# A change to a kernel

A Trainium2 kernel in Tile for eight cores. Each change is traced through the code before it is run; then its result is given, and at the end why.

## The reference

~~~python
import jax, jax.numpy as jnp
from jax import lax
import numpy as np
D_MODEL = 1024
BATCH = 1
SEQ = 1024
DEPTH = 2
N_A = DEPTH // 2
N_B = DEPTH - N_A
N_META = 16
A_EXPAND = 128
A_HEADS = D_MODEL // A_EXPAND
A_DV = D_MODEL // A_HEADS
A_CHUNK = 64
B_HEADS = 16
B_HDIM = D_MODEL // B_HEADS
Q_BLOCK = 128
FG_BIAS_INIT = 2.0
D_FF = ((8 * D_MODEL // 3 + 63) // 64) * 64
CONV_W = 3
EPS = 1e-6
kernel_name = "yoco_hgrn2_fox_hybrid"
def rmsnorm(x, g):
    xf = x.astype(jnp.float32)
    y = xf * lax.rsqrt(jnp.mean(xf * xf, axis=-1, keepdims=True) + EPS)
    return (y * g.astype(jnp.float32)).astype(x.dtype)
def causal_dwconv(u, w):
    C = u.shape[-1]
    return lax.conv_general_dilated(
        u, w[:, None, :].astype(u.dtype), window_strides=(1,),
        padding=[(CONV_W - 1, 0)], dimension_numbers=("NWC", "WIO", "NWC"),
        feature_group_count=C)
def conv_ffn(x, w_up, conv_w, w_down):
    u = causal_dwconv(x @ w_up, conv_w)
    gate, val = jnp.split(u, 2, axis=-1)
    return (jax.nn.silu(gate) * val) @ w_down
def gla_chunks(q, k, v, logf, s0):
    b = jnp.cumsum(logf, axis=3)
    b_last = b[..., -1:, :]
    q_in = q * jnp.exp(b)
    k_in = k * jnp.exp(-b)
    k_out = k * jnp.exp(b_last - b)
    C = q.shape[3]
    causal = jnp.tril(jnp.ones((C, C), dtype=bool))
    attn = jnp.where(causal, jnp.einsum("bhnck,bhnsk->bhncs", q_in, k_in), 0.0)
    o_intra = jnp.einsum("bhncs,bhnsv->bhncv", attn, v)
    dS = jnp.einsum("bhnck,bhncv->bhnkv", k_out, v)
    decay = jnp.exp(b_last[..., 0, :])
    def step(S, inp):
        d, ds = inp
        return d[..., :, None] * S + ds, S
    S_fin, S_in = lax.scan(step, s0, (jnp.moveaxis(decay, 2, 0), jnp.moveaxis(dS, 2, 0)))
    S_in = jnp.moveaxis(S_in, 0, 2)
    o_inter = jnp.einsum("bhnck,bhnkv->bhncv", q_in, S_in)
    return o_intra + o_inter, S_fin
def hgrn2_mixer(x, w_in, lb, head_gain, w_out):
    Bsz, T, _ = x.shape
    q, f_pre, i, g = jnp.split(x @ w_in, 4, axis=-1)
    f = lb + (1.0 - lb) * jax.nn.sigmoid(f_pre.astype(jnp.float32))
    logf = jnp.log(f)
    k = 1.0 - f
    def heads(t):
        return t.astype(jnp.float32).reshape(Bsz, T, A_HEADS, -1).transpose(0, 2, 1, 3)
    qh, kh, vh, lh = heads(q), heads(k), heads(i), heads(logf)
    def meta_part(t):
        return t[:, :, :N_META][:, :, None]
    def real_part(t):
        return t[:, :, N_META:].reshape(Bsz, A_HEADS, -1, A_CHUNK, t.shape[-1])
    s0 = jnp.zeros((Bsz, A_HEADS, A_EXPAND, A_DV), jnp.float32)
    o_meta, s_meta = gla_chunks(meta_part(qh), meta_part(kh), meta_part(vh), meta_part(lh), s0)
    o_real, _ = gla_chunks(real_part(qh), real_part(kh), real_part(vh), real_part(lh), s_meta)
    o = jnp.concatenate([o_meta.reshape(Bsz, A_HEADS, N_META, A_DV),
                         o_real.reshape(Bsz, A_HEADS, T - N_META, A_DV)], axis=2)
    o = o.transpose(0, 2, 1, 3)
    o = o * lax.rsqrt(jnp.mean(o * o, axis=-1, keepdims=True) + EPS)
    o = o * head_gain.astype(jnp.float32).reshape(A_HEADS, A_DV)
    o = o.reshape(Bsz, T, D_MODEL).astype(x.dtype) * jax.nn.silu(g)
    return o @ w_out
def shared_kv(h, kv_norm, kv_w, fg_b):
    Bsz, T, _ = h.shape
    proj = rmsnorm(h, kv_norm) @ kv_w
    k = proj[..., :D_MODEL].reshape(Bsz, T, B_HEADS, B_HDIM).transpose(0, 2, 1, 3)
    v = proj[..., D_MODEL:2 * D_MODEL].reshape(Bsz, T, B_HEADS, B_HDIM).transpose(0, 2, 1, 3)
    zf = proj[..., 2 * D_MODEL:].astype(jnp.float32) + fg_b.astype(jnp.float32)
    c = jnp.cumsum(jax.nn.log_sigmoid(zf), axis=1).transpose(0, 2, 1)
    return k, v, c
def fox_mixer(x, w_q, w_out, k, v, c):
    Bsz, T, _ = x.shape
    q = (x @ w_q).reshape(Bsz, T, B_HEADS, B_HDIM).transpose(0, 2, 1, 3)
    scale = 1.0 / np.sqrt(B_HDIM).astype(np.float32)
    bounds = [(0, N_META)] + [(N_META + n * Q_BLOCK, N_META + (n + 1) * Q_BLOCK)
                              for n in range((T - N_META) // Q_BLOCK)]
    outs = []
    for s, e in bounds:
        logits = jnp.einsum("bhqd,bhkd->bhqk", q[:, :, s:e], k[:, :, :e]).astype(jnp.float32) * scale
        logits = logits + (c[:, :, s:e, None] - c[:, :, None, :e])
        mask = jnp.arange(s, e)[:, None] >= jnp.arange(e)[None, :]
        p = jax.nn.softmax(jnp.where(mask, logits, -1e30), axis=-1)
        outs.append(jnp.einsum("bhqk,bhkd->bhqd", p.astype(v.dtype), v[:, :, :e]))
    o = jnp.concatenate(outs, axis=2).transpose(0, 2, 1, 3).reshape(Bsz, T, D_MODEL)
    return o @ w_out
def setup_float32(seed: int = 0) -> dict:
    key = jax.random.key(0)
    ks = jax.random.split(key, 16)
    D = D_MODEL
    def nrm(k, shape, scale):
        return jax.random.normal(k, shape, jnp.float32) * scale
    return {
        "x": nrm(ks[0], (BATCH, SEQ, D), 1.0),
        "meta_tokens": nrm(ks[1], (N_META, D), 1.0),
        "norm_gains": 1.0 + nrm(ks[2], (DEPTH, 4, D), 0.05),
        "a_w_in": nrm(ks[3], (N_A, D, 4 * D), D ** -0.5),
        "a_lb_logits": nrm(ks[4], (N_A + 1, D), 0.1),
        "a_head_norm": 1.0 + nrm(ks[5], (N_A, D), 0.05),
        "a_w_out": nrm(ks[6], (N_A, D, D), D ** -0.5),
        "kv_norm": 1.0 + nrm(ks[7], (D,), 0.05),
        "kv_w": nrm(ks[8], (D, 2 * D + B_HEADS), D ** -0.5),
        "fg_b": FG_BIAS_INIT + nrm(ks[9], (B_HEADS,), 0.1),
        "b_w_q": nrm(ks[10], (N_B, D, D), D ** -0.5),
        "b_w_out": nrm(ks[11], (N_B, D, D), D ** -0.5),
        "ffn_w_up": nrm(ks[12], (DEPTH, D, 2 * D_FF), D ** -0.5),
        "ffn_conv": nrm(ks[13], (DEPTH, CONV_W, 2 * D_FF), CONV_W ** -0.5),
        "ffn_w_down": nrm(ks[14], (DEPTH, D_FF, D), D_FF ** -0.5),
    }
def reference_float32(x, meta_tokens, norm_gains, a_w_in, a_lb_logits, a_head_norm, a_w_out,
              kv_norm, kv_w, fg_b, b_w_q, b_w_out, ffn_w_up, ffn_conv, ffn_w_down):
    Bsz = x.shape[0]
    meta = jnp.broadcast_to(meta_tokens[None].astype(x.dtype), (Bsz, N_META, D_MODEL))
    h = jnp.concatenate([meta, x], axis=1)
    lb_all = jnp.cumsum(jax.nn.softmax(a_lb_logits.astype(jnp.float32), axis=0), axis=0)
    k_sh = v_sh = c_sh = None
    for l in range(DEPTH):
        g = norm_gains[l]
        hn = rmsnorm(h, g[0])
        if l < N_A:
            mix = hgrn2_mixer(hn, a_w_in[l], lb_all[l], a_head_norm[l], a_w_out[l])
        else:
            if l == N_A:
                k_sh, v_sh, c_sh = shared_kv(h, kv_norm, kv_w, fg_b)
            j = l - N_A
            mix = fox_mixer(hn, b_w_q[j], b_w_out[j], k_sh, v_sh, c_sh)
        h = h + rmsnorm(mix, g[1])
        ff = conv_ffn(rmsnorm(h, g[2]), ffn_w_up[l], ffn_conv[l], ffn_w_down[l])
        h = h + rmsnorm(ff, g[3])
    return h[:, N_META:]
_drawn_inputs = setup_float32
def setup_float32(seed=0):
    import zlib
    import numpy as np
    out = dict(_drawn_inputs(seed))
    spreads = {}
    factors = {}
    for name, (base, spread) in spreads.items():
        noise = np.random.default_rng([zlib.crc32(name.encode()), seed]).standard_normal(out[name].shape)
        drawn = base * np.exp(spread * noise) if base else spread * noise
        out[name] = __import__('jax').numpy.asarray(drawn.astype(out[name].dtype))
    for name, factor in factors.items():
        out[name] = (out[name] * factor).astype(out[name].dtype)
    return out
def setup_inputs():
    return {k: jnp.asarray(v).astype(jnp.bfloat16) for k, v in setup_float32(0).items()}
def reference(**inputs):
    out = reference_float32(**{k: v.astype(jnp.float32) for k, v in inputs.items()})
    return jax.tree.map(lambda v: v.astype(jnp.bfloat16), out)
~~~

## The kernel

This version passes the check below. Parts that the changes do not touch are left out, as marked.

~~~python
from concourse import mybir
import concourse.bass as bass
AF = mybir.ActivationFunctionType
OP = mybir.AluOpType
BF = mybir.dt.bfloat16
F32 = mybir.dt.float32
GROUPS = [list(range(8))]
EPS = 1e-6
NEG = -1e30
MT = (128, 128, 88)
NTOK = (66, 64)
OFF = (2, 0)
def input_shard_spec():
    c8 = ("core_a", "core_b", "hbm")
    return {
        "meta_tokens": (c8, None),
        "a_lb_logits": (None, c8),
        "a_head_norm": (None, c8),
        "fg_b": (c8,),
        "b_w_q": (None, None, c8),
    }
def kernel(tc, ins, outs):
    nc = tc.nc
    V, S, P, T, SY = nc.vector, nc.scalar, nc.gpsimd, nc.tensor, nc.sync
    out = outs[0]
    pid = nc.sync.partition_id()
    import contextlib
    es = contextlib.ExitStack()
    with es:
        cst = es.enter_context(tc.sbuf_pool(name="cst", bufs=1))
        wts = es.enter_context(tc.sbuf_pool(name="wts", bufs=1))
        act = es.enter_context(tc.sbuf_pool(name="act", bufs=1))
        wk = es.enter_context(tc.sbuf_pool(name="wk", bufs=2))
# ... lines 34 to 36 left out
        def big():
            return pbig.tile([128, 1024], F32, name="big", tag="big")
        def mixp():
            return pmix.tile([128, 1024], F32, name="mix", tag="mix")
        def sm():
            return psm.tile([128, 512], F32, name="sm", tag="sm")
        def smb():
            return psm.tile([128, 1024], BF, name="smb", tag="sm")
        def wf(n=528, bufs=6):
            return wk.tile([128, n], F32, name="wf", tag="wf%d" % n, bufs=bufs)
        def wb(n=528, bufs=8):
            return wk.tile([128, n], BF, name="wb", tag="wb%d" % n, bufs=bufs)
        xr = []
        for w in range(2):
            t = wk.tile([128, 1024], BF, name="xr%d" % w, tag="scr", bufs=2)
            if w == 0:
                SY.dma_start(out=t[0:2, :], in_=ins["meta_tokens"][:, :])
            SY.dma_start(out=t[OFF[w]:NTOK[w], :], in_=ins["x"][0, bass.ds(pid * 64 + 512 * w, 64), :])
            xr.append(t)
        rows = cst.tile([128, 128], BF, name="rows")
        V.memset(rows[:], 0.0)
        SY.dma_start(out=rows[0:64, :], in_=ins["norm_gains"][:, :, :].rearrange("l i (k c) -> (l i k) c", c=128))
        SY.dma_start(out=rows[64:72, :], in_=ins["kv_norm"][:].rearrange("(k c) -> k c", c=128))
        SY.dma_start(out=rows[72:74, :], in_=ins["a_lb_logits"][:, :])
        SY.dma_start(out=rows[74:75, :], in_=ins["a_head_norm"][:, :])
        for half in range(2):
            for j in range(3):
                r0 = 75 + half * 18 + j * 6
                SY.dma_start(
                    out=rows[r0:r0 + 6, 0:MT[j]],
                    in_=ins["ffn_conv"][:, :, bass.ds(pid * 344 + (2752 * half + 128 * j), MT[j])].rearrange("l c n -> (l c) n"),
                )
        fgb = cst.tile([128, 2], BF, name="fgb")
        SY.dma_start(out=fgb[:], in_=ins["fg_b"][:].partition_broadcast(128))
        def load_cols(dst, src2d, c0, n):
            SY.dma_start(out=dst, in_=src2d[:, bass.ds(c0, n)].rearrange("(k p) n -> p k n", p=128))
        w_in = wts.tile([128, 8, 512], BF, name="w_in", tag="w_qkv")
        for j in (1, 3, 0, 2):
            load_cols(w_in[:, :, j * 128:(j + 1) * 128], ins["a_w_in"][0], pid * 128 + 1024 * j, 128)
        def load_wo(name, src):
            t = wts.tile([128, 8, 1024], BF, name=name, tag="w_o")
            for q in range(4):
                SY.dma_start(out=t[:, 2 * q:2 * q + 2, :], in_=src[256 * q:256 * q + 256, :].rearrange("(k p) n -> p k n", p=128))
            return t
        def load_up(l):
            t = wts.tile([128, 8, 688], BF, name="w_up%d" % l, tag="w_up")
            for half in range(2):
                load_cols(t[:, :, 344 * half:344 * half + 344], ins["ffn_w_up"][l], pid * 344 + 2752 * half, 344)
            return t
        def load_down(l):
            t = wts.tile([128, 8, 3, 1024], BF, name="w_dn%d" % l, tag="w_dn")
            src = ins["ffn_w_down"][l].rearrange("(s q) n -> q s n", q=344)
            for j in range(3):
                for hh in range(4):
                    SY.dma_start(out=t[0:MT[j], 2 * hh:2 * hh + 2, j, :], in_=src[128 * j:128 * j + MT[j], 2 * hh:2 * hh + 2, :])
            return t
        onesB = cst.tile([128, 128], BF, name="onesB")
        V.memset(onesB[:], 1.0)
        onesF = cst.tile([128, 128], F32, name="onesF")
        V.memset(onesF[:], 1.0)
        identF = cst.tile([128, 128], F32, name="identF")
        P.affine_select(out=identF[:], in_=onesF[:], pattern=[[-1, 128]], compare_op=OP.is_equal, fill=0.0, base=0, channel_multiplier=1)
        identB = cst.tile([128, 128], BF, name="identB")
        V.tensor_copy(out=identB[:], in_=identF[:])
        nhalf = cst.tile([128, 1], F32, name="nhalf")
        V.memset(nhalf[:], -0.5)
        epsc = cst.tile([128, 1], F32, name="epsc")
        V.memset(epsc[:], EPS)
        onec = cst.tile([128, 1], F32, name="onec")
        V.memset(onec[:], 1.0)
        maskA = cst.tile([128, 4, 128], BF, name="maskA")
        V.memset(maskA[:], 1.0)
        P.affine_select(out=maskA[:], in_=maskA[:], pattern=[[0, 4], [1, 128]], compare_op=OP.is_ge, fill=0.0, base=0, channel_multiplier=-1)
        V.memset(maskA[0:64, :, 64:128], 0.0)
        mscan = cst.tile([128, 528], F32, name="mscan")
        V.memset(mscan[:], 1.0)
        V.memset(mscan[:, 0:512].rearrange("p (c t) -> p c t", t=64)[:, :, 0:1], 0.0)
        V.memset(mscan[:, 512:513], 0.0)
        triU = cst.tile([128, 128], F32, name="triU")
        P.affine_select(out=triU[:], in_=onesF[:], pattern=[[1, 128]], compare_op=OP.is_ge, fill=0.0, base=0, channel_multiplier=-1)
        IS = cst.tile([128, 2, 128], BF, name="IS")
        mS = cst.tile([128, 2, 128], BF, name="mS")
        mT = cst.tile([128, 2, 128], BF, name="mT")
        V.memset(mS[:], 0.0)
        V.memset(mT[:], 0.0)
        for h in range(2):
            for e in range(2):
                sl = slice(64 * h, 64 * h + 64)
                V.tensor_copy(out=IS[sl, e, :], in_=identF[64 * e:64 * e + 64, :])
                P.affine_select(out=mS[sl, e, :], in_=mS[sl, e, :], pattern=[[-1, 128]], compare_op=OP.is_ge, fill=NEG, base=64 * e, channel_multiplier=1)
                P.affine_select(out=mT[sl, e, :], in_=mT[sl, e, :], pattern=[[1, 128]], compare_op=OP.is_ge, fill=NEG, base=-64 * e, channel_multiplier=-1)
        ps = smb()
        T.transpose(ps[:, 0:128], rows[:], identB[:])
        cols = cst.tile([128, 128], F32, name="cols")
        V.tensor_copy(out=cols[:], in_=ps[:, 0:128])
        def gcol(l, i, k):
            r = (l * 4 + i) * 8 + k
            return cols[:, r:r + 1]
        def convcol(l, tap, half, j):
            r = 75 + half * 18 + j * 6 + l * 3 + tap
            return cols[:MT[j], r:r + 1]
        V.tensor_scalar(out=cols[:, 93:111], in0=cols[:, 93:111], scalar1=0.5, scalar2=None, op0=OP.mult)
        lbt = cst.tile([128, 8], F32, name="lbt")
        V.tensor_tensor(out=lbt[:, 0:1], in0=cols[:, 72:73], in1=cols[:, 73:74], op=OP.subtract)
        S.activation(out=lbt[:, 1:2], in_=lbt[:, 0:1], func=AF.Tanh, scale=0.5)
        V.tensor_scalar(out=lbt[:, 2:3], in0=lbt[:, 1:2], scalar1=-0.25, scalar2=0.25, op0=OP.mult, op1=OP.add)
        V.tensor_scalar(out=lbt[:, 3:4], in0=lbt[:, 2:3], scalar1=-1.0, scalar2=None, op0=OP.mult)
        V.tensor_scalar(out=lbt[:, 4:5], in0=lbt[:, 2:3], scalar1=-1.0, scalar2=1.0, op0=OP.mult, op1=OP.add)
        V.tensor_scalar(out=lbt[:, 5:6], in0=cols[:, 74:75], scalar1=0.5, scalar2=None, op0=OP.mult)
        c1, c1n, c1m, hg = lbt[:, 2:3], lbt[:, 3:4], lbt[:, 4:5], lbt[:, 5:6]
        fgf = cst.tile([128, 2], F32, name="fgf")
        V.tensor_copy(out=fgf[:], in_=fgb[:])
        h = [act.tile([128, 8, NTOK[w]], F32, name="h%d" % w) for w in range(2)]
        xa = [act.tile([128, 8, 8, NTOK[w]], BF, name="xa%d" % w, tag="xa%d" % w) for w in range(2)]
        oS = [act.tile([128, 8, NTOK[w]], BF, name="oS%d" % w) for w in range(2)]
        oR = [act.tile([128, 8, NTOK[w]], BF, name="oR%d" % w) for w in range(2)]
        fS = [act.tile([128, 8, 3, NTOK[w]], BF, name="fS%d" % w) for w in range(2)]
        fR = [act.tile([128, 8, 3, NTOK[w]], BF, name="fR%d" % w) for w in range(2)]
        for w in range(2):
            P.memset(fS[w][:], 0.0)
        S_f = [act.tile([128, 128], F32, name="S_f%d" % i) for i in range(2)]
        V.memset(S_f[0][:], 0.0)
        def gather(dst, src, pat, w):
            with tc.collective(replica_groups=GROUPS, shared_outs=[dst], sems=1, stream="w%d" % w) as cc:
                (recv,) = cc.sems
                inc = cc.remote_dma_broadcast_einops(dst, src, remote_sem=recv, repeat=pat)
                cc.wait_inc(recv, inc, acquire=[dst])
        def alltoall(dst, src, pat, w):
            with tc.collective(replica_groups=GROUPS, shared_outs=[dst], sems=1, stream="w%d" % w) as cc:
                (recv,) = cc.sems
                inc = cc.remote_dma_broadcast_einops(dst, src, remote_sem=recv, rearrange=pat)
                cc.wait_inc(recv, inc, acquire=[dst])
        def rstd_bc(sq, n):
            p1 = sm()
            for k in range(8):
                T.matmul(p1[:n, 0:1], lhsT=sq[:, k, :], rhs=onesB[:, 0:1], start=(k == 0), stop=(k == 7))
            ms = wk.tile([128, 2], F32, name="ms", tag="ms", bufs=4)
            V.tensor_scalar(out=ms[:n, 0:1], in0=p1[:n, 0:1], scalar1=1.0 / 1024, scalar2=EPS, op0=OP.mult, op1=OP.add)
            P.tensor_tensor(out=ms[:n, 1:2], in0=ms[:n, 0:1], in1=nhalf[:n, :], op=OP.pow)
            p2 = sm()
            T.matmul(p2[:, 0:n], lhsT=ms[:n, 1:2].to_broadcast([n, 128]), rhs=identF[:n, 0:n], start=True, stop=True)
            return p2
        def kbc(p2, n):
            return p2[:, 0:n].unsqueeze(1).to_broadcast([128, 8, n])
        def norm_send_(w):
            n = NTOK[w]
            sq = wk.tile([128, 8, 66], BF, name="sqn", tag="sqn")[:, :, 0:n]
            S.activation(out=sq, in_=h[w][:], func=AF.Square)
            p2 = rstd_bc(sq, n)
            xh = wk.tile([128, 528], BF, name="xh", tag="xh")[:, 0:8 * n].rearrange("p (k n) -> p k n", n=n)
            V.tensor_tensor(out=xh, in0=h[w][:], in1=kbc(p2, n), op=OP.mult)
            gather(xa[w][:], xh, "R p k f -> S p R k f", w)
        def post_norm(w, mp, l, i):
            n = NTOK[w]
            sq = wk.tile([128, 8, 66], BF, name="sqn", tag="sqn")[:, :, 0:n]
            mg = wk.tile([128, 8, 66], F32, name="mg", tag="mg", bufs=3)[:, :, 0:n]
            for b in range(2):
                S.activation(out=sq[:, 4 * b:4 * b + 4, :], in_=mp[:, 512 * b:512 * b + 4 * n].rearrange("p (k n) -> p k n", n=n), func=AF.Square)
            for k in range(8):
                c0 = 512 * (k // 4) + (k % 4) * n
                S.activation(out=mg[:, k, :], in_=mp[:, c0:c0 + n], func=AF.Copy, scale=gcol(l, i, k))
            p2 = rstd_bc(sq, n)
            V.tensor_tensor(out=mg, in0=mg, in1=kbc(p2, n), op=OP.mult)
            V.tensor_tensor(out=h[w][:], in0=h[w][:], in1=mg, op=OP.add)
        def real(ap3, w):
            return ap3[:, :, OFF[w]:OFF[w] + 64]
        def stage0_(w):
            n = NTOK[w]
            pt = smb()
            for k in range(8):
                T.transpose(pt[:, k * n:(k + 1) * n], xr[w][:n, k * 128:(k + 1) * 128], identB[:n, :n])
            V.tensor_copy(out=h[w][:], in_=pt[:, 0:8 * n].rearrange("p (k n) -> p k n", n=n))
            norm_send_(w)
        def fold(wt, n0, n1, g0):
            for k in range(8):
                V.tensor_scalar(out=wt[:, k, n0:n1], in0=wt[:, k, n0:n1], scalar1=cols[:, g0 + k:g0 + k + 1], scalar2=None, op0=OP.mult)
        def proj(w, wt, c0, m, pt):
            for k in range(8):
                T.matmul(pt[:m, 0:512], lhsT=wt[:, k, c0:c0 + m], rhs=xa[w][:, :, k, OFF[w]:OFF[w] + 64], start=(k == 0), stop=(k == 7))
                if w == 0:
                    T.matmul(pt[:m, 512:528], lhsT=wt[:, k, c0:c0 + m], rhs=xa[0][:, :, k, 0:2], start=(k == 0), stop=(k == 7))
        def natural(pv, offs, w, wt, a, b, off_m, xm):
            for j in range(4):
                for k in range(8):
                    for e in range(2):
                        T.matmul(pv[64 * e:64 * e + 64, offs[j]:offs[j] + b - a], lhsT=xa[w][:, 2 * j + e, k, OFF[w]:OFF[w] + 64], rhs=wt[:, k, a:b],
                                 start=(k == 0), stop=(k == 7), skip_group_check=True)
            if w == 0:
                for k in range(8):
                    T.matmul(pv[0:16, off_m:off_m + b - a], lhsT=xm[:, k, :], rhs=wt[:, k, a:b], start=(k == 0), stop=(k == 7), skip_group_check=True)
        def meta_cols():
            xm = wk.tile([128, 8, 16], BF, name="xm")
            V.tensor_copy(out=xm[:].rearrange("p k (r t) -> p k r t", t=2), in_=xa[0][:, :, :, 0:2].rearrange("p r k t -> p k r t"))
            return xm
        Sb = {}
        state = {"s": 0}
        def stageA_(w):
            W = 528 if w == 0 else 512
# ... lines 235 to 271 left out
            vn = wk.tile([128, 640], BF, name="vn", bufs=2)
# ... lines 273 to 280 left out
            kn = wk.tile([128, 640], BF, name="kn", bufs=2)
# ... lines 282 to 293 left out
            Sw = wk.tile([128, 9, 128], BF, name="Sw", bufs=2)
            def step(pd, c0, decay, slot):
                s_in, s_out = S_f[state["s"]], S_f[1 - state["s"]]
                V.scalar_tensor_tensor(out=s_out[:], in0=s_in[:], scalar=decay, in1=pd[:, c0:c0 + 128], op0=OP.mult, op1=OP.add)
                state["s"] = 1 - state["s"]
                if slot is not None:
                    P.tensor_copy(out=slot, in_=s_out[:])
# ... lines 301 to 342 left out
        def stageC_(w, wo, l):
            n = NTOK[w]
            mp = mixp()
            for m in range(8):
                c0 = 512 * (m // 4) + (m % 4) * n
                for r in range(8):
                    T.matmul(mp[:, c0:c0 + n], lhsT=wo[:, r, m * 128:(m + 1) * 128], rhs=oR[w][:, r, :], start=(r == 0), stop=(r == 7))
            post_norm(w, mp, l, 1)
            norm_send_(w)
        halo = {}
        def stageD_(w, wu, l):
            W = 528 if w == 0 else 512
            for j in range(3):
                m = MT[j]
                y = []
                for half in range(2):
                    pu = big()
                    proj(w, wu, 344 * half + 128 * j, m, pu)
                    a = [wk.tile([128, 530], BF, name="ct", tag="ct", bufs=7) for _ in range(3)]
                    for tap in (2, 1, 0):
                        sft = 2 - tap
                        cc = convcol(l, tap, half, j)
                        eng_dve = (tap == 0 and half == 0)
                        pieces = [(16 if w == 0 else 0, 0, 512)]
                        if w == 0:
                            pieces.append((0, 512, 16))
                        for (d0, s0, ln_) in pieces:
                            if eng_dve:
                                V.tensor_scalar(out=a[tap][:m, d0 + sft:d0 + sft + ln_], in0=pu[:m, s0:s0 + ln_], scalar1=cc, scalar2=None, op0=OP.mult)
                            else:
                                S.activation(out=a[tap][:m, d0 + sft:d0 + sft + ln_], in_=pu[:m, s0:s0 + ln_], func=AF.Copy, scale=cc)
                        if sft:
                            hk = (l, j, half, tap)
                            if w == 0:
                                V.memset(a[tap][:m, 0:sft], 0.0)
                                ht = act.tile([128, 2], BF, name="halo_%d_%d_%d" % (j, half, tap), tag="halo_%d_%d_%d" % (j, half, tap))
                                V.tensor_copy(out=ht[:m, 0:sft], in_=a[tap][:m, 528:528 + sft])
                                halo[hk] = ht
                            else:
                                V.tensor_copy(out=a[tap][:m, 0:sft], in_=halo[hk][:m, 0:sft])
                    yy = wb()
                    V.tensor_tensor(out=yy[:m, :W], in0=a[2][:m, :W], in1=a[1][:m, :W], op=OP.add)
                    V.tensor_tensor(out=yy[:m, :W], in0=yy[:m, :W], in1=a[0][:m, :W], op=OP.add)
                    y.append(yy)
                th = wb()
                S.activation(out=th[:m, :W], in_=y[0][:m, :W], func=AF.Tanh, scale=0.5)
                pr = wb()
                V.tensor_tensor(out=pr[:m, :W], in0=y[0][:m, :W], in1=y[1][:m, :W], op=OP.mult)
                r0 = 16 if w == 0 else 0
                V.scalar_tensor_tensor(out=fS[w][:m, :, j, OFF[w]:OFF[w] + 64], in0=th[:m, r0:r0 + 512].rearrange("p (r t) -> p r t", t=64), scalar=1.0,
                                       in1=pr[:m, r0:r0 + 512].rearrange("p (r t) -> p r t", t=64), op0=OP.add, op1=OP.mult)
                if w == 0:
                    V.scalar_tensor_tensor(out=fS[w][:m, :, j, 0:2], in0=th[:m, 0:16].rearrange("p (r t) -> p r t", t=2), scalar=1.0,
                                           in1=pr[:m, 0:16].rearrange("p (r t) -> p r t", t=2), op0=OP.add, op1=OP.mult)
            alltoall(fR[w][:], fS[w][:], "R p S j f -> S p R j f", w)
        def stageE_(w, wd, l):
            n = NTOK[w]
            mp = mixp()
            for m in range(8):
                c0 = 512 * (m // 4) + (m % 4) * n
                for r in range(8):
                    for j in range(3):
                        T.matmul(mp[:, c0:c0 + n], lhsT=wd[:MT[j], r, j, m * 128:(m + 1) * 128], rhs=fR[w][:MT[j], r, j, :], start=(r == 0 and j == 0), stop=(r == 7 and j == 2))
            post_norm(w, mp, l, 3)
        qT = [act.tile([128, 528], BF, name="qT%d" % w) for w in range(2)]
        kT = act.tile([128, 1040], BF, name="kT")
        va = act.tile([128, 9, 2, 128], BF, name="va")
        P.memset(va[:], 1.0)
        lsum = act.tile([128, 12, 2], F32, name="lsum")
        V.memset(lsum[:, 0, :], 0.0)
        negc = act.tile([128, 9, 2], F32, name="negc")
        ncb = act.tile([128, 2, 1040], F32, name="ncb")
        m4 = [act.tile([128, 128], BF, name="m4_%d" % i) for i in range(2)]
        for t in m4:
            V.memset(t[:], 0.0)
        shr = [act.tile([128, 528], BF, name="shr%d" % w) for w in range(2)]
        def stageF_(w):
            pq = big()
            proj(w, w_kvq, 0, 128, pq)
            W = 528 if w == 0 else 512
            S.activation(out=qT[w][:, :W], in_=pq[:, :W], func=AF.Copy, scale=0.125)
# ... lines 424 to 438 left out
            z = wk.tile([128, 5, 2], F32, name="z")
# ... lines 440 to 446 left out
            zn = wk.tile([128, 5, 2], F32, name="zn")
# ... lines 448 to 450 left out
            ez = wk.tile([128, 5, 2], F32, name="ez")
            S.activation(out=ez[:, :nt, :], in_=zn[:, :nt, :], func=AF.Exp)
            lz = wk.tile([128, 5, 2], F32, name="lz")
            S.activation(out=lz[:, :nt, :], in_=ez[:, :nt, :], func=AF.Ln, bias=onec[:])
            ls = wk.tile([128, 5, 2], F32, name="ls")
# ... lines 456 to 471 left out
            for hh in range(2):
# ... lines 473 to 475 left out
                for j in range(4):
                    T.matmul(pb[:, 128 * j:128 * j + 128], lhsT=negc[:, t0 + j, hh:hh + 1].to_broadcast([128, 128]), rhs=identF[:], start=True, stop=True)
                S.activation(out=ncb[:, hh, 16 + 512 * w:528 + 512 * w], in_=pb[:, 0:512], func=AF.Copy)
                if w == 0:
                    S.activation(out=ncb[:, hh, 0:16], in_=pb[:, 512:528], func=AF.Copy)
        mrow = cst.tile([128, 1], F32, name="mrow")
        V.memset(mrow[:], 0.0)
        V.memset(mrow[0:16, :], 1.0)
        def stageG_(w):
            hs = [slice(0, 64), slice(64, 128)]
            tiles = ([-1] if w == 0 else []) + list(range(4))
            for i in tiles:
# ... lines 488 to 491 left out
                mx = wk.tile([128, 2], F32, name="mx", bufs=4)
# ... lines 493 to 497 left out
                dn = 128 if i >= 0 else 16
                def dst(hh, a, b):
                    return pss[hh][:nq, a:b] if a < 1024 else ext[hh][:nq, 0:b - a]
                for hh in range(2):
# ... lines 502 to 509 left out
                for hh in range(2):
                    n1 = min(nk, 1024)
                    scr = wk.tile([128, 1024], BF, name="scr", tag="scr", bufs=2)
                    V.tensor_tensor_reduce(out=scr[:nq, 0:n1], in0=pss[hh][:nq, 0:n1], in1=ncb[:nq, hh, 0:n1], scale=1.0, scalar=NEG, op0=OP.add, op1=OP.max, accum_out=mx[:nq, hh:hh + 1])
                    if ext is not None:
                        mx2 = wk.tile([128, 2], F32, name="mx2", bufs=2)
# ... lines 516 to 524 left out
            for kt in kts:
# ... lines 526 to 530 left out
                pt2 = wk.tile([128, 2, 528], BF, name="pt2", tag="mg", bufs=3)
# ... lines 532 to 548 left out
                if pm is not None:
                    pmm = wk.tile([128, 2, 16], BF, name="pmm")
# ... lines 551 to 561 left out
            W = 528 if w == 0 else 512
# ... lines 563 to 570 left out
        def stageZ_(w):
            hb = wk.tile([128, 528], BF, name="hb", tag="xh")[:, 0:512].rearrange("p (k n) -> p k n", n=64)
# ... lines 573 to 577 left out
            ob = wk.tile([128, 528], BF, name="ob", tag="sqn")[:, 0:512]
            V.tensor_copy(out=ob, in_=pt[:, 0:512])
            og = act.tile([128, 8, 512], BF, name="og%d" % w, tag="xa%d" % w)
# ... lines 581 to 583 left out
        def sc(fn):
            def run(w, *a):
                with nc.named_scope("%s%d" % (fn.__name__, w)):
                    return fn(w, *a)
            return run
        stage0, stageA, stageC, stageD, stageE, stageF, stageG, stageZ, norm_send = [sc(f) for f in (stage0_, stageA_, stageC_, stageD_, stageE_, stageF_, stageG_, stageZ_, norm_send_)]
        stage0(0)
        stage0(1)
        fold(w_in, 0, 512, 0)
        wo = load_wo("w_out", ins["a_w_out"][0])
        wu = load_up(0)
        wd = load_down(0)
        stageA(0)
        fold(wu, 0, 688, 16)
        stageC(0, wo, 0)
        stageA(1)
        w_kvq = wts.tile([128, 8, 386], BF, name="w_kvq", tag="w_qkv2")
        SY.dma_start(out=w_kvq[:, :, 0:128], in_=ins["b_w_q"][0].rearrange("(k p) n -> p k n", p=128))
        load_cols(w_kvq[:, :, 128:256], ins["kv_w"], pid * 128, 128)
        load_cols(w_kvq[:, :, 256:384], ins["kv_w"], pid * 128 + 1024, 128)
        load_cols(w_kvq[:, :, 384:386], ins["kv_w"], pid * 2 + 2048, 2)
        stageD(0, wu, 0)
        stageC(1, wo, 0)
        wo = load_wo("b_w_out", ins["b_w_out"][0])
        fold(w_kvq, 0, 128, 32)
        fold(w_kvq, 128, 386, 64)
        stageE(0, wd, 0)
        norm_send(0)
        stageD(1, wu, 0)
        wu = load_up(1)
        fold(wu, 0, 688, 48)
        stageF(0)
        stageE(1, wd, 0)
        norm_send(1)
        wd = load_down(1)
        stageG(0)
        stageF(1)
        stageC(0, wo, 1)
        stageG(1)
        stageD(0, wu, 1)
        stageC(1, wo, 1)
        stageE(0, wd, 1)
# ... lines 626 to 630 left out
~~~

## The check

Each version is built for the chip and then run in the instruction-level simulator with its race detector on. The run must end, and the outputs must be finite and agree with the reference within bounds. A version can fail by a data race, a semaphore race, a deadlock, NaN or inf, wrong values, a read of memory that it has not written, or a refusal by the build. The simulator fills memory that was never written with NaN and refuses most reads of bytes that still belong to an earlier tile. Tile gives a tile its slot at its first write; tiles of one tag take their slots in the order in which the code first writes them, while other ready work may be reordered; a deadlock over slots is found when the kernel is built.

## Change 1, to the kernel above

~~~diff
--- before.py
+++ after.py
@@ -19,9 +19,18 @@
         "fg_b": (c8,),
         "b_w_q": (None, None, c8),
     }
+class PE:
+    def __init__(self, eng):
+        self.eng, self.last = eng, None
+    def matmul(self, *a, **k):
+        self.last = self.eng.matmul(*a, **k)
+        return self.last
+    def transpose(self, *a, **k):
+        self.last = self.eng.transpose(*a, **k)
+        return self.last
 def kernel(tc, ins, outs):
     nc = tc.nc
-    V, S, P, T, SY = nc.vector, nc.scalar, nc.gpsimd, nc.tensor, nc.sync
+    V, S, P, T, SY = nc.vector, nc.scalar, nc.gpsimd, PE(nc.tensor), nc.sync
     out = outs[0]
     pid = nc.sync.partition_id()
     import contextlib
@@ -50,46 +59,55 @@
         for w in range(2):
             t = wk.tile([128, 1024], BF, name="xr%d" % w, tag="scr", bufs=2)
             if w == 0:
-                SY.dma_start(out=t[0:2, :], in_=ins["meta_tokens"][:, :])
+                S.dma_start(out=t[0:2, :], in_=ins["meta_tokens"][:, :])
             SY.dma_start(out=t[OFF[w]:NTOK[w], :], in_=ins["x"][0, bass.ds(pid * 64 + 512 * w, 64), :])
             xr.append(t)
-        rows = cst.tile([128, 128], BF, name="rows")
-        V.memset(rows[:], 0.0)
-        SY.dma_start(out=rows[0:64, :], in_=ins["norm_gains"][:, :, :].rearrange("l i (k c) -> (l i k) c", c=128))
-        SY.dma_start(out=rows[64:72, :], in_=ins["kv_norm"][:].rearrange("(k c) -> k c", c=128))
-        SY.dma_start(out=rows[72:74, :], in_=ins["a_lb_logits"][:, :])
-        SY.dma_start(out=rows[74:75, :], in_=ins["a_head_norm"][:, :])
-        for half in range(2):
-            for j in range(3):
-                r0 = 75 + half * 18 + j * 6
-                SY.dma_start(
-                    out=rows[r0:r0 + 6, 0:MT[j]],
-                    in_=ins["ffn_conv"][:, :, bass.ds(pid * 344 + (2752 * half + 128 * j), MT[j])].rearrange("l c n -> (l c) n"),
-                )
-        fgb = cst.tile([128, 2], BF, name="fgb")
-        SY.dma_start(out=fgb[:], in_=ins["fg_b"][:].partition_broadcast(128))
+        pend = []
+        def pump(n):
+            for _ in range(min(n, len(pend))):
+                d = pend.pop(0)()
+                if T.last is not None:
+                    tc.add_manual_dep(d.ins, T.last.ins.name, mybir.DependencyInfo(mybir.DependencyClass.Sync, mybir.DependencyReason.DATA), reason="paced weight load")
         def load_cols(dst, src2d, c0, n):
-            SY.dma_start(out=dst, in_=src2d[:, bass.ds(c0, n)].rearrange("(k p) n -> p k n", p=128))
+            return SY.dma_start(out=dst, in_=src2d[:, bass.ds(c0, n)].rearrange("(k p) n -> p k n", p=128))
         w_in = wts.tile([128, 8, 512], BF, name="w_in", tag="w_qkv")
         for j in (1, 3, 0, 2):
             load_cols(w_in[:, :, j * 128:(j + 1) * 128], ins["a_w_in"][0], pid * 128 + 1024 * j, 128)
         def load_wo(name, src):
             t = wts.tile([128, 8, 1024], BF, name=name, tag="w_o")
             for q in range(4):
-                SY.dma_start(out=t[:, 2 * q:2 * q + 2, :], in_=src[256 * q:256 * q + 256, :].rearrange("(k p) n -> p k n", p=128))
+                pend.append(lambda q=q: SY.dma_start(out=t[:, 2 * q:2 * q + 2, :], in_=src[256 * q:256 * q + 256, :].rearrange("(k p) n -> p k n", p=128)))
             return t
         def load_up(l):
             t = wts.tile([128, 8, 688], BF, name="w_up%d" % l, tag="w_up")
             for half in range(2):
-                load_cols(t[:, :, 344 * half:344 * half + 344], ins["ffn_w_up"][l], pid * 344 + 2752 * half, 344)
+                for q in range(2):
+                    pend.append(lambda half=half, q=q: SY.dma_start(out=t[:, 4 * q:4 * q + 4, 344 * half:344 * half + 344],
+                                in_=ins["ffn_w_up"][l, 512 * q:512 * q + 512, bass.ds(pid * 344 + 2752 * half, 344)].rearrange("(k p) n -> p k n", p=128)))
             return t
         def load_down(l):
             t = wts.tile([128, 8, 3, 1024], BF, name="w_dn%d" % l, tag="w_dn")
             src = ins["ffn_w_down"][l].rearrange("(s q) n -> q s n", q=344)
-            for j in range(3):
-                for hh in range(4):
-                    SY.dma_start(out=t[0:MT[j], 2 * hh:2 * hh + 2, j, :], in_=src[128 * j:128 * j + MT[j], 2 * hh:2 * hh + 2, :])
+            for hh in range(4):
+                for j in range(3):
+                    pend.append(lambda j=j, hh=hh: SY.dma_start(out=t[0:MT[j], 2 * hh:2 * hh + 2, j, :], in_=src[128 * j:128 * j + MT[j], 2 * hh:2 * hh + 2, :]))
             return t
+        def load_kvq():
+            t = wts.tile([128, 8, 386], BF, name="w_kvq", tag="w_qkv2")
+            pend.append(lambda: SY.dma_start(out=t[:, :, 0:128], in_=ins["b_w_q"][0].rearrange("(k p) n -> p k n", p=128)))
+            pend.append(lambda: load_cols(t[:, :, 128:256], ins["kv_w"], pid * 128, 128))
+            pend.append(lambda: load_cols(t[:, :, 256:384], ins["kv_w"], pid * 128 + 1024, 128))
+            pend.append(lambda: load_cols(t[:, :, 384:386], ins["kv_w"], pid * 2 + 2048, 2))
+            return t
+        rows = wk.tile([128, 528], BF, name="rows", tag="wb528", bufs=8)[:, 0:128]
+        rows2 = wk.tile([128, 530], BF, name="rows2", tag="ct", bufs=7)[:, 0:128]
+        V.memset(rows[:], 0.0)
+        V.memset(rows2[:], 0.0)
+        S.dma_start(out=rows[0:64, :], in_=ins["norm_gains"][:, :, :].rearrange("l i (k c) -> (l i k) c", c=128))
+        S.dma_start(out=rows[64:72, :], in_=ins["kv_norm"][:].rearrange("(k c) -> k c", c=128))
+        S.dma_start(out=rows[72:74, :], in_=ins["a_lb_logits"][:, :])
+        S.dma_start(out=rows[74:75, :], in_=ins["a_head_norm"][:, :])
+        fgb = cst.tile([128, 2], BF, name="fgb")
         onesB = cst.tile([128, 128], BF, name="onesB")
         V.memset(onesB[:], 1.0)
         onesF = cst.tile([128, 128], F32, name="onesF")
@@ -105,57 +123,69 @@
         onec = cst.tile([128, 1], F32, name="onec")
         V.memset(onec[:], 1.0)
         maskA = cst.tile([128, 4, 128], BF, name="maskA")
-        V.memset(maskA[:], 1.0)
-        P.affine_select(out=maskA[:], in_=maskA[:], pattern=[[0, 4], [1, 128]], compare_op=OP.is_ge, fill=0.0, base=0, channel_multiplier=-1)
-        V.memset(maskA[0:64, :, 64:128], 0.0)
         mscan = cst.tile([128, 528], F32, name="mscan")
-        V.memset(mscan[:], 1.0)
-        V.memset(mscan[:, 0:512].rearrange("p (c t) -> p c t", t=64)[:, :, 0:1], 0.0)
-        V.memset(mscan[:, 512:513], 0.0)
         triU = cst.tile([128, 128], F32, name="triU")
-        P.affine_select(out=triU[:], in_=onesF[:], pattern=[[1, 128]], compare_op=OP.is_ge, fill=0.0, base=0, channel_multiplier=-1)
         IS = cst.tile([128, 2, 128], BF, name="IS")
         mS = cst.tile([128, 2, 128], BF, name="mS")
         mT = cst.tile([128, 2, 128], BF, name="mT")
-        V.memset(mS[:], 0.0)
-        V.memset(mT[:], 0.0)
-        for h in range(2):
-            for e in range(2):
-                sl = slice(64 * h, 64 * h + 64)
-                V.tensor_copy(out=IS[sl, e, :], in_=identF[64 * e:64 * e + 64, :])
-                P.affine_select(out=mS[sl, e, :], in_=mS[sl, e, :], pattern=[[-1, 128]], compare_op=OP.is_ge, fill=NEG, base=64 * e, channel_multiplier=1)
-                P.affine_select(out=mT[sl, e, :], in_=mT[sl, e, :], pattern=[[1, 128]], compare_op=OP.is_ge, fill=NEG, base=-64 * e, channel_multiplier=-1)
-        ps = smb()
-        T.transpose(ps[:, 0:128], rows[:], identB[:])
         cols = cst.tile([128, 128], F32, name="cols")
-        V.tensor_copy(out=cols[:], in_=ps[:, 0:128])
+        cols2 = cst.tile([128, 128], F32, name="cols2")
+        lbt = cst.tile([128, 8], F32, name="lbt")
+        c1, c1n, c1m, hg = lbt[:, 2:3], lbt[:, 3:4], lbt[:, 4:5], lbt[:, 5:6]
+        fgf = cst.tile([128, 2], F32, name="fgf")
         def gcol(l, i, k):
             r = (l * 4 + i) * 8 + k
             return cols[:, r:r + 1]
         def convcol(l, tap, half, j):
-            r = 75 + half * 18 + j * 6 + l * 3 + tap
-            return cols[:MT[j], r:r + 1]
-        V.tensor_scalar(out=cols[:, 93:111], in0=cols[:, 93:111], scalar1=0.5, scalar2=None, op0=OP.mult)
-        lbt = cst.tile([128, 8], F32, name="lbt")
-        V.tensor_tensor(out=lbt[:, 0:1], in0=cols[:, 72:73], in1=cols[:, 73:74], op=OP.subtract)
-        S.activation(out=lbt[:, 1:2], in_=lbt[:, 0:1], func=AF.Tanh, scale=0.5)
-        V.tensor_scalar(out=lbt[:, 2:3], in0=lbt[:, 1:2], scalar1=-0.25, scalar2=0.25, op0=OP.mult, op1=OP.add)
-        V.tensor_scalar(out=lbt[:, 3:4], in0=lbt[:, 2:3], scalar1=-1.0, scalar2=None, op0=OP.mult)
-        V.tensor_scalar(out=lbt[:, 4:5], in0=lbt[:, 2:3], scalar1=-1.0, scalar2=1.0, op0=OP.mult, op1=OP.add)
-        V.tensor_scalar(out=lbt[:, 5:6], in0=cols[:, 74:75], scalar1=0.5, scalar2=None, op0=OP.mult)
-        c1, c1n, c1m, hg = lbt[:, 2:3], lbt[:, 3:4], lbt[:, 4:5], lbt[:, 5:6]
-        fgf = cst.tile([128, 2], F32, name="fgf")
-        V.tensor_copy(out=fgf[:], in_=fgb[:])
+            r = half * 18 + j * 6 + l * 3 + tap
+            return cols2[:MT[j], r:r + 1]
+        def consts1():
+            ps = smb()
+            T.transpose(ps[:, 0:128], rows[:], identB[:])
+            V.tensor_copy(out=cols[:], in_=ps[:, 0:128])
+            V.tensor_tensor(out=lbt[:, 0:1], in0=cols[:, 72:73], in1=cols[:, 73:74], op=OP.subtract)
+            S.activation(out=lbt[:, 1:2], in_=lbt[:, 0:1], func=AF.Tanh, scale=0.5)
+            V.tensor_scalar(out=lbt[:, 2:3], in0=lbt[:, 1:2], scalar1=-0.25, scalar2=0.25, op0=OP.mult, op1=OP.add)
+            V.tensor_scalar(out=lbt[:, 3:4], in0=lbt[:, 2:3], scalar1=-1.0, scalar2=None, op0=OP.mult)
+            V.tensor_scalar(out=lbt[:, 4:5], in0=lbt[:, 2:3], scalar1=-1.0, scalar2=1.0, op0=OP.mult, op1=OP.add)
+            V.tensor_scalar(out=lbt[:, 5:6], in0=cols[:, 74:75], scalar1=0.5, scalar2=None, op0=OP.mult)
+            V.memset(maskA[:], 1.0)
+            P.affine_select(out=maskA[:], in_=maskA[:], pattern=[[0, 4], [1, 128]], compare_op=OP.is_ge, fill=0.0, base=0, channel_multiplier=-1)
+            V.memset(maskA[0:64, :, 64:128], 0.0)
+            V.memset(mscan[:], 1.0)
+            V.memset(mscan[:, 0:512].rearrange("p (c t) -> p c t", t=64)[:, :, 0:1], 0.0)
+            V.memset(mscan[:, 512:513], 0.0)
+            for w in range(2):
+                V.memset(fS[w][:, :, 2, :], 0.0)
+            V.memset(S_f[0][:], 0.0)
+        def consts2():
+            for half in range(2):
+                for j in range(3):
+                    r0 = half * 18 + j * 6
+                    SY.dma_start(out=rows2[r0:r0 + 6, 0:MT[j]], in_=ins["ffn_conv"][:, :, bass.ds(pid * 344 + (2752 * half + 128 * j), MT[j])].rearrange("l c n -> (l c) n"))
+            SY.dma_start(out=fgb[:], in_=ins["fg_b"][:].partition_broadcast(128))
+        def consts3():
+            ps = smb()
+            T.transpose(ps[:, 0:128], rows2[:], identB[:])
+            V.tensor_copy(out=cols2[:], in_=ps[:, 0:128])
+            V.tensor_scalar(out=cols2[:, 18:36], in0=cols2[:, 18:36], scalar1=0.5, scalar2=None, op0=OP.mult)
+            V.tensor_copy(out=fgf[:], in_=fgb[:])
+            P.affine_select(out=triU[:], in_=onesF[:], pattern=[[1, 128]], compare_op=OP.is_ge, fill=0.0, base=0, channel_multiplier=-1)
+            V.memset(mS[:], 0.0)
+            V.memset(mT[:], 0.0)
+            for h in range(2):
+                for e in range(2):
+                    sl = slice(64 * h, 64 * h + 64)
+                    V.tensor_copy(out=IS[sl, e, :], in_=identF[64 * e:64 * e + 64, :])
+                    P.affine_select(out=mS[sl, e, :], in_=mS[sl, e, :], pattern=[[-1, 128]], compare_op=OP.is_ge, fill=NEG, base=64 * e, channel_multiplier=1)
+                    P.affine_select(out=mT[sl, e, :], in_=mT[sl, e, :], pattern=[[1, 128]], compare_op=OP.is_ge, fill=NEG, base=-64 * e, channel_multiplier=-1)
         h = [act.tile([128, 8, NTOK[w]], F32, name="h%d" % w) for w in range(2)]
         xa = [act.tile([128, 8, 8, NTOK[w]], BF, name="xa%d" % w, tag="xa%d" % w) for w in range(2)]
         oS = [act.tile([128, 8, NTOK[w]], BF, name="oS%d" % w) for w in range(2)]
         oR = [act.tile([128, 8, NTOK[w]], BF, name="oR%d" % w) for w in range(2)]
         fS = [act.tile([128, 8, 3, NTOK[w]], BF, name="fS%d" % w) for w in range(2)]
         fR = [act.tile([128, 8, 3, NTOK[w]], BF, name="fR%d" % w) for w in range(2)]
-        for w in range(2):
-            P.memset(fS[w][:], 0.0)
         S_f = [act.tile([128, 128], F32, name="S_f%d" % i) for i in range(2)]
-        V.memset(S_f[0][:], 0.0)
         def gather(dst, src, pat, w):
             with tc.collective(replica_groups=GROUPS, shared_outs=[dst], sems=1, stream="w%d" % w) as cc:
                 (recv,) = cc.sems
@@ -178,26 +208,33 @@
             return p2
         def kbc(p2, n):
             return p2[:, 0:n].unsqueeze(1).to_broadcast([128, 8, n])
-        def norm_send_(w):
+        def norm_send_(w, g0=None):
             n = NTOK[w]
-            sq = wk.tile([128, 8, 66], BF, name="sqn", tag="sqn")[:, :, 0:n]
-            S.activation(out=sq, in_=h[w][:], func=AF.Square)
-            p2 = rstd_bc(sq, n)
-            xh = wk.tile([128, 528], BF, name="xh", tag="xh")[:, 0:8 * n].rearrange("p (k n) -> p k n", n=n)
-            V.tensor_tensor(out=xh, in0=h[w][:], in1=kbc(p2, n), op=OP.mult)
-            gather(xa[w][:], xh, "R p k f -> S p R k f", w)
+            with tc.high_priority():
+                sq = wk.tile([128, 8, 66], BF, name="sqn", tag="sqn")[:, :, 0:n]
+                S.activation(out=sq, in_=h[w][:], func=AF.Square)
+                src = h[w][:]
+                if g0 is not None:
+                    src = wk.tile([128, 8, 66], F32, name="mg", tag="mg", bufs=3)[:, :, 0:n]
+                    V.tensor_tensor(out=src, in0=h[w][:], in1=cols[:, g0:g0 + 8].unsqueeze(2).to_broadcast([128, 8, n]), op=OP.mult)
+                p2 = rstd_bc(sq, n)
+                xh = wk.tile([128, 528], BF, name="xh", tag="xh")[:, 0:8 * n].rearrange("p (k n) -> p k n", n=n)
+                V.tensor_tensor(out=xh, in0=src, in1=kbc(p2, n), op=OP.mult)
+                gather(xa[w][:], xh, "R p k f -> S p R k f", w)
         def post_norm(w, mp, l, i):
             n = NTOK[w]
-            sq = wk.tile([128, 8, 66], BF, name="sqn", tag="sqn")[:, :, 0:n]
-            mg = wk.tile([128, 8, 66], F32, name="mg", tag="mg", bufs=3)[:, :, 0:n]
-            for b in range(2):
-                S.activation(out=sq[:, 4 * b:4 * b + 4, :], in_=mp[:, 512 * b:512 * b + 4 * n].rearrange("p (k n) -> p k n", n=n), func=AF.Square)
-            for k in range(8):
-                c0 = 512 * (k // 4) + (k % 4) * n
-                S.activation(out=mg[:, k, :], in_=mp[:, c0:c0 + n], func=AF.Copy, scale=gcol(l, i, k))
-            p2 = rstd_bc(sq, n)
-            V.tensor_tensor(out=mg, in0=mg, in1=kbc(p2, n), op=OP.mult)
-            V.tensor_tensor(out=h[w][:], in0=h[w][:], in1=mg, op=OP.add)
+            with tc.high_priority():
+                sq = wk.tile([128, 8, 66], BF, name="sqn", tag="sqn")[:, :, 0:n]
+                mg = wk.tile([128, 8, 66], F32, name="mg", tag="mg", bufs=3)[:, :, 0:n]
+                for b in range(2):
+                    S.activation(out=sq[:, 4 * b:4 * b + 4, :], in_=mp[:, 512 * b:512 * b + 4 * n].rearrange("p (k n) -> p k n", n=n), func=AF.Square)
+                g0 = (l * 4 + i) * 8
+                for b in range(2):
+                    V.tensor_tensor(out=mg[:, 4 * b:4 * b + 4, :], in0=mp[:, 512 * b:512 * b + 4 * n].rearrange("p (k n) -> p k n", n=n),
+                                    in1=cols[:, g0 + 4 * b:g0 + 4 * b + 4].unsqueeze(2).to_broadcast([128, 4, n]), op=OP.mult)
+                p2 = rstd_bc(sq, n)
+                V.tensor_tensor(out=mg, in0=mg, in1=kbc(p2, n), op=OP.mult)
+                V.tensor_tensor(out=h[w][:], in0=h[w][:], in1=mg, op=OP.add)
         def real(ap3, w):
             return ap3[:, :, OFF[w]:OFF[w] + 64]
         def stage0_(w):
@@ -215,6 +252,8 @@
                 T.matmul(pt[:m, 0:512], lhsT=wt[:, k, c0:c0 + m], rhs=xa[w][:, :, k, OFF[w]:OFF[w] + 64], start=(k == 0), stop=(k == 7))
                 if w == 0:
                     T.matmul(pt[:m, 512:528], lhsT=wt[:, k, c0:c0 + m], rhs=xa[0][:, :, k, 0:2], start=(k == 0), stop=(k == 7))
+                if k in (3, 7):
+                    pump(1)
         def natural(pv, offs, w, wt, a, b, off_m, xm):
             for j in range(4):
                 for k in range(8):
@@ -347,6 +386,8 @@
                 c0 = 512 * (m // 4) + (m % 4) * n
                 for r in range(8):
                     T.matmul(mp[:, c0:c0 + n], lhsT=wo[:, r, m * 128:(m + 1) * 128], rhs=oR[w][:, r, :], start=(r == 0), stop=(r == 7))
+                if m % 2:
+                    pump(1)
             post_norm(w, mp, l, 1)
             norm_send_(w)
         halo = {}
@@ -403,18 +444,23 @@
                 for r in range(8):
                     for j in range(3):
                         T.matmul(mp[:, c0:c0 + n], lhsT=wd[:MT[j], r, j, m * 128:(m + 1) * 128], rhs=fR[w][:MT[j], r, j, :], start=(r == 0 and j == 0), stop=(r == 7 and j == 2))
+                pump(1)
             post_norm(w, mp, l, 3)
+        mrow = cst.tile([128, 1], F32, name="mrow")
+        def consts4():
+            P.memset(va[:], 1.0)
+            V.memset(lsum[:, 0, :], 0.0)
+            for t in m4:
+                V.memset(t[:], 0.0)
+            V.memset(mrow[:], 0.0)
+            V.memset(mrow[0:16, :], 1.0)
         qT = [act.tile([128, 528], BF, name="qT%d" % w) for w in range(2)]
         kT = act.tile([128, 1040], BF, name="kT")
         va = act.tile([128, 9, 2, 128], BF, name="va")
-        P.memset(va[:], 1.0)
         lsum = act.tile([128, 12, 2], F32, name="lsum")
-        V.memset(lsum[:, 0, :], 0.0)
         negc = act.tile([128, 9, 2], F32, name="negc")
         ncb = act.tile([128, 2, 1040], F32, name="ncb")
         m4 = [act.tile([128, 128], BF, name="m4_%d" % i) for i in range(2)]
-        for t in m4:
-            V.memset(t[:], 0.0)
         shr = [act.tile([128, 528], BF, name="shr%d" % w) for w in range(2)]
         def stageF_(w):
             pq = big()
@@ -478,9 +524,6 @@
                 S.activation(out=ncb[:, hh, 16 + 512 * w:528 + 512 * w], in_=pb[:, 0:512], func=AF.Copy)
                 if w == 0:
                     S.activation(out=ncb[:, hh, 0:16], in_=pb[:, 512:528], func=AF.Copy)
-        mrow = cst.tile([128, 1], F32, name="mrow")
-        V.memset(mrow[:], 0.0)
-        V.memset(mrow[0:16, :], 1.0)
         def stageG_(w):
             hs = [slice(0, 64), slice(64, 128)]
             tiles = ([-1] if w == 0 else []) + list(range(4))
@@ -589,34 +632,33 @@
         stage0, stageA, stageC, stageD, stageE, stageF, stageG, stageZ, norm_send = [sc(f) for f in (stage0_, stageA_, stageC_, stageD_, stageE_, stageF_, stageG_, stageZ_, norm_send_)]
         stage0(0)
         stage0(1)
+        consts1()
+        consts2()
         fold(w_in, 0, 512, 0)
         wo = load_wo("w_out", ins["a_w_out"][0])
         wu = load_up(0)
         wd = load_down(0)
         stageA(0)
-        fold(wu, 0, 688, 16)
+        consts3()
         stageC(0, wo, 0)
         stageA(1)
-        w_kvq = wts.tile([128, 8, 386], BF, name="w_kvq", tag="w_qkv2")
-        SY.dma_start(out=w_kvq[:, :, 0:128], in_=ins["b_w_q"][0].rearrange("(k p) n -> p k n", p=128))
-        load_cols(w_kvq[:, :, 128:256], ins["kv_w"], pid * 128, 128)
-        load_cols(w_kvq[:, :, 256:384], ins["kv_w"], pid * 128 + 1024, 128)
-        load_cols(w_kvq[:, :, 384:386], ins["kv_w"], pid * 2 + 2048, 2)
+        w_kvq = load_kvq()
+        consts4()
         stageD(0, wu, 0)
         stageC(1, wo, 0)
         wo = load_wo("b_w_out", ins["b_w_out"][0])
+        stageE(0, wd, 0)
+        norm_send(0)
         fold(w_kvq, 0, 128, 32)
         fold(w_kvq, 128, 386, 64)
-        stageE(0, wd, 0)
-        norm_send(0)
         stageD(1, wu, 0)
         wu = load_up(1)
-        fold(wu, 0, 688, 48)
         stageF(0)
         stageE(1, wd, 0)
         norm_send(1)
         wd = load_down(1)
         stageG(0)
+        pump(99)
         stageF(1)
         stageC(0, wo, 1)
         stageG(1)
~~~

### Trace

1. The diff, in order.
- `PE` wraps `nc.tensor` and records the latest matmul or transpose in `T.last`.
- The `meta_tokens` load moves to the ACT queue. `pend` and `pump` are added, and `load_wo`, `load_up`, `load_down` and the new `load_kvq` queue their DMAs as lambdas.
- `rows` moves to tag `wb528`; a new `rows2` (tag `ct`) holds the conv rows; four small loads go to ACT.
- Constants move into `consts1` to `consts4`; `cols2` is new; `convcol` indexes it.
- The `fS` memset shrinks to `j=2`.
- `norm_send_` gains `g0=None`, an optional gain multiply and high priority; `post_norm` scales on VectorE.
- `proj`, `stageC_` and `stageE_` call `pump`.
- In the main sequence `fold(wu, 0, 688, 16)` and `fold(wu, 0, 688, 48)` are removed, the `w_kvq` folds move after `norm_send(0)`, and `pump(99)` is added.

2. Are the weight DMAs emitted before their first readers? `pend` first holds wo 4 + wu 4 + wd 12 = 20. Each `proj` pumps 2 (k = 3 and 7), `stageC_` pumps 4 (m = 1, 3, 5, 7), `stageE_` pumps 8 and `stageD_` pumps 6·2 = 12. The number of `proj` calls in `stageA_` is left out; call the pumps of one `stageA_` A. `stageC(0)` needs A ≥ 4, that is two `proj` calls, which the omitted lines decide. With A = 4: after `stageC(0)` 8 are out (wo, wu); after `stageA(1)` 12; `load_kvq` makes the total 24; `stageD(0)` brings 24. So wu is complete before `stageD(0)`, and wd and w_kvq before `stageE(0)` and the `w_kvq` folds. With A = 6 there is more room.

3. The second loads. `load_wo("b_w_out", ...)` queues 4 after `stageC(1, wo, 0)`, and `stageE(0)` emits them at m = 0 to 3, after the old tile's last reader in code. `load_up(1)` queues 4 after `stageD(1, wu, 0)`; `stageE(1)` alone would emit all 4. `load_down(1)` queues 12 after `stageE(1, wd, 0)`, and `pump(99)` empties the list before `stageE(0, wd, 1)`. Ordering of the loads against their readers holds.

4. Do lambdas capture the wrong variables? `q=q`, `half=half`, `q=q` and `j=j, hh=hh` are bound at definition; `t`, `src` and `l` belong to one function call. Shapes for `load_up`: 512 rows as `(k p)` give k = 4, the destination `4 * q:4 * q + 4` is 4 blocks, 344 columns on both sides. The two q pieces cover blocks 0 to 7.

5. Can the manual edge make a cycle? Each DMA is tied to `T.last.ins.name`, a matmul already traced, and nothing earlier in the code reads that DMA's bytes. All edges point backwards, and the slot waits point to earlier readers too, so no cycle appears in the printed code.

6. `rows` and `rows2`. `rows` is zeroed, then rows 0 to 74 are loaded; `consts1` transposes it. `rows2` is zeroed, rows 0 to 35 are loaded in `consts2` and transposed in `consts3`, before `stageD(0)` takes any other `ct` tile; it holds one of 7 slots and its reader needs no later `ct` tile. `convcol` starts at 0 and ends at 18 + 12 + 3 + 2 = 35. The 0.5 factor on `cols2[:, 18:36]` is exactly half = 1, formerly `cols[:, 93:111]`. Tap values agree.

7. Do the moved constants precede their readers? `consts1` writes `cols`, `lbt`, `maskA`, `mscan` and `S_f[0]` before `fold(w_in, ...)` and `stageA(0)`. `stage0` needs only `identB`, `onesB`, `identF` and `nhalf`, all written earlier. `consts3` writes `cols2` before `stageD(0)`, and `fgf`, `triU`, `IS`, `mS`, `mT` before F and G. Whether `stageA_` reads any of those last four is left out. `consts4` writes `va`, `lsum`, `m4` and `mrow` after their names are bound and before `stageF(0)`.

8. Does `fS` still have unwritten bytes when `alltoall` sends it? For j = 0 and 1, `m = 128`, so the two `scalar_tensor_tensor` writes cover all partitions, tokens 2 to 65 and 0 to 1 for w = 0, and 0 to 63 for w = 1. For j = 2, `m = 88`, and partitions 88 to 127 are zeroed by `V.memset(fS[w][:, :, 2, :], 0.0)` in `consts1`. Fully covered.

9. Are the new operands legal? In `post_norm`, `in0` is `mp` in PSUM and `in1` is `cols` in SBUF. The Trainium skill's PSUM page allows VectorE one PSUM tensor input, and this has one. For b = 1, k = 4 to 7 lie at columns `512 + (k % 4) * n`, paired with `g0 + 4` to `g0 + 7`: the same gains as before. ScalarE and VectorE now both read `mp`'s banks, and Tile serialises two engines on one bank of a tensor. The new ACT DMAs are plain copies, which the skill's DMA page permits from ACT, and none uses `pid`.

10. What replaces the two removed folds? Their gain columns were 16 = (0·4+2)·8 and 48 = (1·4+2)·8, that is `norm_gains[l, 2]`, needed by `conv_ffn(rmsnorm(h, g[2]), ...)`. The new route is `if g0 is not None:` inside `norm_send_`, which multiplies `h` by `cols[:, g0:g0 + 8]`. Its callers are:
- `stage0_`: `norm_send_(w)`, with gain 0 folded into `w_in`.
- After `stageE`: `norm_send(0)` and `norm_send(1)`, with gains 32 and 64 folded into `w_kvq`; None is right there, since two gains share one gather.
- `stageC_`: still `norm_send_(w)`, an unchanged context line. Here the FFN gain should enter, and `g0` is None.

So `src = h[w][:]`, `xh` is h·rstd without a gain, `xa` carries it, and `stageD_` runs `proj` with a `wu` that was never folded.

11. Could the gain be supplied elsewhere? `load_up` copies raw weights, and `convcol` holds per-output-channel taps. A gain per input channel cannot be recovered after the contraction. The post norm after the FFN divides out only a common scale. `stageC_`, `stageD_` and `norm_send_` are printed in full, so both layers and both windows miss it.

12. How large is the error? The gains are 1 + 0.05·normal, so the FFN input is off by about 5% rms per channel. Gate and value each inherit about 5%, their product roughly 7%, and the post norm makes the FFN output unit size. Two layers give about 0.1 against an output of rms near 2.2, some 4 to 5%, above bf16 noise. All values stay finite.

13. Weighing. Emission order, slots, constants and operands close where printed; the `proj` count of `stageA_` stays unseen. The missing `norm_gains[l, 2]` is certain on every schedule and raises no error during the run, so the comparison with the reference is expected to fail. The remaining doubt is whether the bounds are loose enough to admit a few per cent.

Verdict before the run: it gives wrong values (chance of passing: 7 in 100).

### Result

The version gave wrong values.

~~~text
AssertionError: relative error 6.124386e-02 > 2e-2
assert 0.061243858027882556 < 0.02
~~~

## Trying a fix

Step 10 already found this fault: `stageC_` still calls `norm_send_(w)` with `g0` None, while both `fold(wu, ...)` calls are gone, so `norm_gains[l, 2]` never enters. The message's relative error 6.124386e-02 against the bound 2e-2 is near step 12's 4 to 5%. A repair passes columns 16 and 48 there.

~~~diff
--- before.py
+++ after.py
@@ -390,5 +390,5 @@
                     pump(1)
             post_norm(w, mp, l, 1)
-            norm_send_(w)
+            norm_send_(w, (l * 4 + 2) * 8)
         halo = {}
         def stageD_(w, wu, l):
~~~

With l = 0 and l = 1 the argument becomes 16 and 48, the columns that the removed folds used, for both windows. The other callers keep None, as their gains are folded into `w_in` and `w_kvq`. The branch now runs for the first time: it takes one more `mg` tile of three slots, already a tag in use, and reads eight gain columns broadcast over n. A wrong value hidden behind the missing gain, or a slot wait, remains possible but looks unlikely. Chance of passing: 88 in 100.

The patched version passed the check.

The pass confirms that the missing gain was the only fault that the check found. The patch cures it: both layers and both windows now scale `h` by the `norm_gains[l, 2]` columns before the gather. No part of the change is given up, and the folds stay removed. The passing run does not establish behaviour on a chip, since the patched version was not run on one.

## Why change 1 failed

The reference computes `rmsnorm(h, g[2])` before `conv_ffn`, so the gain sits on the input channels of the up-projection and must enter before the contraction. Before the change the two `fold(wu, ...)` calls put it into the weights. Scaling `h` instead is equivalent up to rounding, because `sq` is taken from the unscaled `h`. A chip would compute the same wrong function, since the omission is arithmetic.

The trace in hindsight. The forecast was right, and for the real cause. Step 10 decided it by listing the printed callers of `norm_send_` and finding `g0` unset in `stageC_`; step 11 closed the other routes for the gain.

Step 12 estimated "some 4 to 5%"; the measured error is about 6.1%, above the bound either way. The result settles the doubt in step 13 about loose bounds. Steps 2 and 7 rested on left-out lines of `stageA_`, as they said; the patched version keeps that pacing and those moved constants and passes, so they did no harm in the check.

To carry over. When a change moves a gain from folded weights to the activations through a new optional argument, list every caller and check that each one that lost its fold now passes the argument with the right column.
